# A change to a kernel

A Trainium2 kernel in raw Bass. Each change is traced through the code before it is run; then its result is given, and at the end why.

## The inputs

From the reference program:

~~~python
D_MODEL = 1024
BATCH = 1
SEQ = 256
DEPTH = 2
D_MIX = D_MODEL
HG_HEADS = 4
HG_DK = 64
HG_DV = 64
HG_QK = HG_HEADS * HG_DK
HG_W = HG_HEADS * HG_DV
GD_HEADS = 4
GD_DK = 128
GD_DV = 128
GD_QK = GD_HEADS * GD_DK
GD_W = GD_HEADS * GD_DV
RG_W = D_MIX - HG_W - GD_W
RG_BLOCKS = 4
RG_BD = RG_W // RG_BLOCKS
RG_C = 8.0
CONV_W = 4
D_FF = 2816
CHUNK = 64
EPS = 1e-6
SPLIT_SIZES = (HG_QK, HG_QK, HG_W, HG_W, GD_QK, GD_QK, GD_W, GD_W, GD_HEADS, GD_HEADS, RG_W, RG_W)
SPLIT_POINTS = tuple(int(p) for p in np.cumsum(SPLIT_SIZES)[:-1])
N_IN = int(sum(SPLIT_SIZES))
DEPTH_2 = 1
PLE_DIM = 256
RET_HEADS = 4
RET_QK_DIM = 256
RET_V_DIM = 512
RET_CHUNK = 128
RET_ROPE_BASE = 10000.0
DIL_GROUPS = ((128, 1), (512, 4), (2048, 16))
DIL_SLOTS = 8
DIL_HEAD_DIM = 64
DIL_BLOCK = 128
ROPE_THETA = 500000.0
ROPE_DIM = DIL_HEAD_DIM // 4
D_FF_2 = 4 * D_MODEL
RET_QK_W = RET_HEADS * RET_QK_DIM
RET_V_W = RET_HEADS * RET_V_DIM
DIL_HEADS = len(DIL_GROUPS) * DIL_SLOTS
def setup_inputs(seed=0):
    out = dict(first_inputs(seed))
    for name, value in second_inputs(seed + 1).items():
        if name != "x":
            out[name + "_2"] = value
    return out
def setup_inputs(seed=0):
    import zlib
    import numpy as np
    out = dict(_drawn_inputs(seed))
    spreads = {}
    factors = {'hg_norm_w': 4.696,
     'gd_norm_w': 3.373,
     'rg_br': 6.645,
     'rg_bi': 4.56,
     'norm_ffn2': 3.65,
     'b_gate_2': 8.0,
     'g_post_mix_2': 4.082,
     'g_pre_mlp_2': 12.963,
     'g_post_mlp_2': 19.656,
     'g_pre_ple_2': 33.549,
     'b_ple_gate_2': 64.0,
     'g_post_ple_2': 25.806}
    for name, (base, spread) in spreads.items():
        noise = np.random.default_rng([zlib.crc32(name.encode()), seed]).standard_normal(out[name].shape)
        drawn = base * np.exp(spread * noise) if base else spread * noise
        out[name] = jnp.asarray(drawn.astype(out[name].dtype))
    for name, factor in factors.items():
        out[name] = (out[name] * factor).astype(out[name].dtype)
    return out
~~~

## The kernel

This version passes the check below. Parts that the changes do not touch are left out, as marked.

~~~python
from contextlib import ExitStack
import numpy as np
import concourse.bass as bass
from concourse import mybir
ALU = mybir.AluOpType
ACT = mybir.ActivationFunctionType
AX = mybir.AxisListType
F32 = mybir.dt.float32
F32R = mybir.dt.float32r
I32 = mybir.dt.int32
P = 128
T = 256
NT = T // P
D = 1024
KD = D // P
# ... lines 16 to 18 left out
PANEL = KD * PC
EPS = 1e-6
LEVELS = [64, 32, 16, 8, 4, 2, 1]
HG_H, HG_D = 4, 64
GD_H, GD_D = 4, 128
HP = P // 2
GATES0 = 4 * 256 + 4 * 512
RGX0 = GATES0 + 2 * GD_H
RET_H, RET_QK, RET_V = 4, 256, 512
DIL_G, DIL_S, DIL_D = 3, 8, 64
DIL_HALF = DIL_D // 4 // 2
# ... lines 30 to 35 stand in the diff
        ("gd_norm_w", 2), ("gd_conv_w", 96), ("rg_conv_w", 16), ("rg_conv_b", 4), ("rg_br", 4),
        ("rg_bi", 4), ("rg_lambda", 4), ("dt_rows", 2), ("a_log_rows", 2)]
COL_AT = {}
NCOL = 0
for _name, _n in COLS:
    COL_AT[_name] = NCOL
    NCOL += _n
CONSTS = [("ident", P), ("head_ones", P), ("half_ident", HP),
# ... lines 44 to 89 left out
def build(nc, ap, out, stop_at=None):
    ctx = ExitStack()
    with ctx:
        def sb(name, shape, dt=F32):
            return ctx.enter_context(nc.sbuf_tensor(name, shape, dt))
        sems = {}
        def sem(name):
            if name not in sems:
                sems[name] = ctx.enter_context(nc.semaphore(name))
            return sems[name]
        raw = sb("raw", [P, RAW_SLOTS, PANEL])
        w_hi = sb("w_hi", [P, SPLIT_SLOTS, PANEL], F32R)
        w_lo = sb("w_lo", [P, SPLIT_SLOTS, PANEL], F32R)
# ... lines 103 to 105 left out
        op_lo = sb("op_lo", [P, OP_SLOTS, 2 * T], F32R)
        x = sb("x", [P, KD, T])
        u32 = sb("u32", [P, KD, T])
        sq = sb("sq", [P, KD, T])
        act_t = sb("act_t", [P, 2, 2 * T])
        hid = sb("hid", [P, 2, 2 * T])
        rstd = sb("rstd", [P, T])
# ... lines 113 to 121 left out
        acc = ctx.enter_context(nc.psum_tensor("acc", [P, KD * T], F32))
        colb = ctx.enter_context(nc.psum_tensor("colb", [P, 3, 2 * T], F32))
        aux = ctx.enter_context(nc.psum_tensor("aux", [P, 2 * T], F32))
        bank = [acc[:, 512 * i:512 * i + 512] for i in range(4)]
# ... lines 126 to 128 left out
        def c(name, i=0, n=1, rows=P):
            o = COL_AT[name] + i
            return cols[0:rows, o:o + n]
# ... lines 132 to 134 left out
        ident, ones, head_ones = k("ident", 0, P), one_row[:, :], k("head_ones", 0, P)
# ... lines 136 to 144 left out
        def bc(v, axis, n):
            s = list(v.shape)
            s.insert(axis, n)
            return v.unsqueeze(axis).broadcast_to(s)
# ... lines 149 to 219 left out
        schedule, panels, ops = [], [], []
        bank_users = []
        n_col = n_act = n_dve = n_row = 0
        count = {"norm": 0, "fill": 0, "x": 0, "normed": 0, "group": 0}
        early = [0, None]
        fresh = [False]
        n_scaled = [0]
        acc_reader = [None]
        def panel(src, kt, ncols, kind, xop, ready, **more):
            nonlocal n_col, n_act, n_dve, n_row
            r = dict(p=len(panels), src=src, kt=kt, nc=ncols, kind=kind, xop=xop, ready=ready, **more)
            if kind != "row" and early[0]:
                n_scaled[0] += 1
                r.update(xop=g_op(early[1]["ops"]), ready=[], gained=count["fill"] if early[0] == EARLY else None, scaled=n_scaled[0],
                         norm=count["norm"], fill=early[1], half=EARLY - early[0])
# ... lines 235 to 253 left out
        def wide(w, c0, ready, dst):
            nonlocal n_col, n_act
            for half in range(2):
                get = (lambda kk, half=half: u_op(4 * half + kk))
                r = dict(p=len(panels), src=w[:, 4 * half:4 * half + 4, c0:c0 + 2 * PC], kt=KD // 2, nc=2 * PC, kind="W",
                         xop=get, ready=ready, half=half, c=n_col, by="act", dst=dst)
# ... lines 260 to 279 left out
        def step(name, **more):
            schedule.append((name, dict(panel=len(panels), nx=count["x"], op=len(ops), **more)))
        def g_op(n_ops):
            def get(kk):
                return tuple(gained_chunk(t, n_ops, kk // 2)[:, kk % 2, :] for t in (op_hi, op_lo))
            return get
        def u_op(kk):
            return u_hi[:, kk, :], u_lo[:, kk, :]
        def fill(**more):
            count["fill"] += 1
            early[0] = EARLY
            early[1] = dict(n=count["fill"], panel=len(panels), ops=len(ops), **more)
# ... lines 292 to 298 stand in the diff
            n = norm_sum("x", "fill", gain=gain, at=at)
            f = fill(norm=n, gain=gain, at=at)
            return f
        def x_update(kind, **more):
            count["x"] += 1
            step("x_update", kind=kind, group=count["group"], **more)
            if kind in ("half", "whole"):
                acc_reader[0] = ("x_updated", 4 * count["x"])
            if kind == "post":
# ... lines 308 to 313 left out
        def op_tiles(r):
            def get(kk):
                s = r["r"] % OP_SLOTS
                return op_hi[:, s, T * kk:T * kk + T], op_lo[:, s, T * kk:T * kk + T]
# ... lines 318 to 320 left out
        def row_gemm_panel(w, i, r, first, last, base=None, woven=False):
            if r is not None:
                ready = [("op_ready", r["r"] + 1)]
                r["panel"] = len(panels)
                get = op_tiles(r)
            else:
                ready = base[0]
                get = (lambda kk, i=i: base[1](2 * i + kk))
            if first and acc_reader[0]:
                ready = ready + [acc_reader[0]]
# ... lines 331 to 357 left out
        def mixer(l):
            f = pre_norm("norm_mix", KD * l)
            w = kpn(ap["w_in"][l])
            ready = [("u_ready", 4 * f)]
# ... lines 362 to 445 left out
        def second_block():
# ... lines 447 to 564 left out
            for i in range(4):
                e = panel(kpn(ap["w_ple_gate_2"][0])[:, :, i * PC:(i + 1) * PC], KD, PC, "A", u_op,
                          [("u_ready", 4 * f)], by="act",
                          evac=("gate_bias", gate_t[:, 2 * i:2 * i + 2, :], "b_ple_gate_2", 2 * i, None))["n"]
            step("ple", evac=e)
            n = norm_sum("gated")
            x_update("post_gated", norm=n, gain="g_post_ple_2")
        if stop_at in (None, "first", "mix2", "mlp2"):
            second_block()
# ... lines 574 to 579 stand in the diff
        def col_bank_free(eng, n):
            by, done = bank_users[n]
            eng.wait_ge(sem(f"{by}_evac"), done)
        def bank_done(eng, r, b):
            if b < 3:
                eng.wait_ge(sem("acc_bank"), 3 * (r["group"] - 1) + b + 1)
            else:
                eng.wait_ge(sem("panel_used"), r["panel"])
# ... lines 588 to 595 left out
        def angles(eng, link, ang, turns, o, part, shift_turns, shift):
            magic = 12582912.0
            tt, ts = eng.tensor_tensor, eng.tensor_scalar
# ... lines 599 to 612 left out
        def _(sp):
# ... lines 614 to 617 left out
            for what, r in schedule:
                if what == "panel":
# ... lines 620 to 623 left out
                    if p >= RAW_SLOTS:
                        sp.wait_ge(sem("w_hi_ready"), p - RAW_SLOTS + 1)
                        sp.wait_ge(sem("w_lo_ready"), p - RAW_SLOTS + 1)
                    dst = raw[:, p % RAW_SLOTS, 0:r["kt"] * r["nc"]].rearrange("p (k n) -> p k n", k=r["kt"])
                    sp.dma_start(dst, r["src"]).then_inc(sem(f"raw_loaded{p % RAW_SLOTS}"), 16)
# ... lines 629 to 632 left out
        def _(pool):
            chain = [0]
            tt, ts = pool.tensor_tensor, pool.tensor_scalar
            def link(ins):
                chain[0] += 1
                ins.then_inc(sem("pool_chain"), 1)
                pool.wait_ge(sem("pool_chain"), chain[0])
            def gate_rows(r):
                pool.wait_ge(sem("gates_rcp"), r["l"] + 1)
                log1p(pool, link, gt[5], gt[4], gt[6], gt[7])
                ts(gt[5], gt[5], 1.0, None, ALU.mult).then_inc(sem("gates_log1p"), 1)
# ... lines 644 to 666 left out
            def rope(r):
                pool.wait_ge(sem("ret_sincos"), 1)
                pool.wait_ge(sem("act_evac"), r["evac"])
# ... lines 670 to 693 left out
            run = {"gate_rows": gate_rows, "rg_scan": rg_scan, "ret_tables": ret_tables, "rope": rope, "dil_tables": dil_tables,
# ... lines 695 to 699 left out
        def _(pe):
            def mm(o, a, b, start=True, stop=True):
                return pe.matmul(o, a, b, start=start, stop=stop, skip_group_check=True)
            def row_part(r, part):
                wh = split_view(w_hi, r).rearrange("p (k n) -> p k n", k=r["kt"])
                wl = split_view(w_lo, r).rearrange("p (k n) -> p k n", k=r["kt"])
                op_ready = dict(r["ready"]).get("op_ready")
                if part == 1:
                    pe.wait_ge(sem("w_lo_ready"), r["p"] + 1)
                if part == 2 and op_ready:
                    pe.wait_ge(sem("op_ready"), op_ready)
                for kk in range(r["kt"]):
                    xh, xl = r["xop"](kk)
                    for m in range(KD):
# ... lines 714 to 719 stand in the diff
                for name, v in r["ready"]:
# ... lines 721 to 727 stand in the diff
                wh = split_view(w_hi, r).rearrange("p (k n) -> p k n", k=r["kt"])
                wl = split_view(w_lo, r).rearrange("p (k n) -> p k n", k=r["kt"])
                if r["kind"] == "row" and r["last"]:
                    pe.wait_ge(sem("w_lo_ready"), p + 1)
                    if op_ready:
                        pe.wait_ge(sem("op_ready"), op_ready)
                    for b in range(4):
                        for kk in range(r["kt"]):
                            xh, xl = r["xop"](kk)
                            for m in (2 * b, 2 * b + 1):
                                o, m_ = acc[:, T * m:T * m + T], slice(P * m, P * m + P)
# ... lines 739 to 746 stand in the diff
                    for part in range(1 if r["woven"] else 3):
                        last = row_part(r, part)
                    if r["woven"]:
                        return
                elif r["kind"] == "P":
                    pe.wait_ge(sem("w_lo_ready"), p + 1)
                    pe.wait_ge(sem("op_ready"), op_ready)
                    for i, o in enumerate([colb[:, (r["c"] + i) % 3, :] for i in range(3)] + [aux[:, :]]):
                        if i < 3:
                            col_bank_free(pe, r["c"] + i - 3)
                        else:
                            pe.wait_ge(sem("rstd_ready"), r["norm"])
                        for m in range(2):
                            for kk in range(2):
                                xh, xl = r["xop"](kk)
# ... lines 762 to 764 left out
                        if i < 3:
                            last.then_inc(sem("p_bank"), 1)
                elif r["kind"] == "W":
                    for ms in ((0, 1),) if r["half"] == 0 else ((0,), (1,)):
                        for part in range(3):
                            if part == 2:
                                pe.wait_ge(sem("w_lo_ready"), p + 1)
                            for m in ms:
                                if r["half"] == 0 and part == 0:
                                    col_bank_free(pe, r["c"] + m - 3)
                                o, m_ = colb[:, (r["c"] + m) % 3, :], slice(P * m, P * m + P)
                                for kk in range(r["kt"]):
                                    xh, xl = r["xop"](kk)
                                    last = mm(o, (xh, xl, xh)[part][:, m_], (wh, wh, wl)[part][:, kk, :],
                                              r["half"] == 0 and part == 0 and kk == 0,
                                              r["half"] == 1 and part == 2 and kk == r["kt"] - 1)
# ... lines 781 to 807 stand in the diff
                last.then_inc(sem("norm_parts"), 1)
            def parts_sum(r):
                pe.wait_ge(sem("parts_copied"), r["fill"]["n"] - 1)
                mm(aux[:, T:2 * T], ones, rstd[:, :]).then_inc(sem("norm_summed"), 1)
            def norm_sum(r):
                if r["next"] == "fill" and r["n"] > 1:
# ... lines 814 to 819 stand in the diff
                    last = mm(aux[:, 0:T], ones, sq[:, kk, :], kk == 0, kk == KD - 1)
                last.then_inc(sem("norm_summed"), 1)
            def gd_ss(r):
                l = r["l"]
                pe.wait_ge(sem("gd_sq"), 4 * l + 4)
                for i in range(8):
                    last = mm(acc[:, T * i:T * i + T], ones, sq[:, i, :])
# ... lines 827 to 857 left out
            def gd_x0(r):
                l = r["l"]
                for j in range(NT):
                    pe.wait_ge(sem("gd_x"), 2 * l + j + 1)
                    for h in range(GD_H):
                        for b in halves:
                            at = slice(HP * h, HP * h + HP)
                            last = mm(bank[j][b, at], xx[b, j, 1, at], ident[b, b])
                    last.then_inc(sem("gd_x0"), 1)
            def gd_y(r):
                l, i = r["l"], r["i"]
                for j in range(NT):
# ... lines 870 to 872 left out
                    for h in range(GD_H):
                        at = slice(HP * h, HP * h + HP)
# ... lines 875 to 880 left out
            def gd_z(r):
                l, i = r["l"], r["i"]
                for j in range(NT):
# ... lines 884 to 888 left out
                    for h in range(GD_H):
                        at, at2 = slice(HP * h, HP * h + HP), slice(HP * (4 + h), HP * (5 + h))
# ... lines 891 to 899 left out
            def hg_level(r):
                l, n = r["l"], r["n"]
                if n == 0:
                    pe.wait_ge(sem("act_evac"), r["evac"])
# ... lines 904 to 913 left out
                for i in range(4 if n else 0):
                    ch, at, o = i // 2, P * (i % 2), slice(HP * i, HP * i + HP)
# ... lines 916 to 950 left out
                        last.then_inc(sem("panel_used"), 1)
# ... lines 952 to 992 left out
                    pe.wait_ge(sem("act_evac"), r["evac"])
# ... lines 994 to 1027 left out
            def dil(r):
                pe.wait_ge(sem("dil_turn_copied"), 12)
                pe.wait_ge(sem("act_evac"), r["evac"])
# ... lines 1031 to 1050 left out
                def values(a):
# ... lines 1052 to 1054 left out
                    for j in range(NT):
                        at = 2 * DIL_D * (a % 4) + DIL_D * j
# ... lines 1057 to 1083 left out
            run = {"panel": gemm, "norm_sum": norm_sum, "gd_ss": gd_ss, "rg_gates": rg_gates,
# ... lines 1085 to 1092 left out
        def _(act):
            chain = [0]
            def link(ins):
                chain[0] += 1
                ins.then_inc(sem("act_chain"), 1)
                act.wait_ge(sem("act_chain"), chain[0])
            def split_hi(r):
                p = r["p"]
                act.wait_ge(sem(f"raw_loaded{p % RAW_SLOTS}"), 16 * (p // RAW_SLOTS + 1))
                if p >= SPLIT_SLOTS:
                    act.wait_ge(sem("panel_used"), p - SPLIT_SLOTS + 1)
                act.activation(split_view(w_hi, r), raw[:, p % RAW_SLOTS, 0:r["kt"] * r["nc"]], ACT.Copy)\
                    .then_inc(sem("w_hi_ready"), 1)
            n_hi = [0]
            def split_hi_to(p):
                while n_hi[0] <= min(p, n_panels - 1):
                    split_hi(panels[n_hi[0]])
                    n_hi[0] += 1
# ... lines 1111 to 1115 left out
            def wide_out(r):
# ... lines 1117 to 1121 left out
                for m in range(NT):
                    if m == 0:
                        act.wait_ge(sem("wide_first"), n_wide[0])
                    else:
                        act.wait_ge(sem("panel_used"), r["p"] + 1)
                    act.activation(r["dst"][:, m, :], colb[:, (r["c"] + m) % 3, :], ACT.Copy).then_inc(sem("act_evac"), 1)
            def panel(r):
                split_hi_to(r["p"] + 1)
                if r.get("scaled"):
                    split_hi_to(r["p"] + 2)
                    if r["half"] == 0:
                        fill(r["fill"])
                if r["kind"] == "W":
# ... lines 1135 to 1147 stand in the diff
                if r.get("scaled"):
                    act.wait_ge(sem("scaled"), r["scaled"])
                else:
                    act.wait_ge(sem("panel_used"), r["p"] + 1)
                src = colb[:, r["c"] % 3, :]
                src2 = src.rearrange("p (a b) -> p a b", b=T)
                what = r["evac"]
                if what[0] == "silu_h":
                    act_t_free(what[1])
# ... lines 1157 to 1160 left out
                elif what[0] == "tap":
                    act.activation(what[1], src2, ACT.Copy)
                    for t in range(2):
                        ins = act.activation(what[2][:, t, :], src2[:, t, :], ACT.Copy, scale=c("gd_conv_w", what[3] + t))
                elif what[0] == "gate_bias":
                    if what[4] is not None and what[4] >= 2:
                        act.wait_ge(sem("ya_gated"), what[4] - 1)
                    for m in range(2):
                        dst = what[1] if len(what[1].shape) == 3 else what[1].rearrange("p (a b) -> p a b", b=T)
                        ins = act.activation(dst[:, m, :], src2[:, m, :], ACT.Sigmoid, bias=c(what[2], what[3] + m))
                else:
# ... lines 1172 to 1177 stand in the diff
                link(act.activation(o, s, ACT.Ln, bias=bias_eps, scale=scale))
                return act.activation(o, o, ACT.Exp, scale=-0.5, bias=b2)
            def norm_sum(r):
                def chunk(b):
                    if r["x"] == 0:
                        act.wait_ge(sem(f"x_loaded{b}"), 16)
                        act.wait_ge(sem("cols_loaded"), 16)
                    else:
                        act.wait_ge(sem("x_updated"), 4 * (r["x"] - 1) + b + 1)
                def high(b):
                    chunk(b)
                    if b == 3:
                        act.wait_ge(sem("panel_used"), r["panel"])
# ... lines 1191 to 1193 left out
                    ins.then_inc(sem("g_hi_ready"), 1)
                def square(b):
                    s = slice(2 * b, 2 * b + 2)
                    if r["src"] == "x":
                        chunk(b)
                        src = x[:, s, :]
                    elif r["src"] == "acc":
                        bank_done(act, r, b)
                        src = bank[b].rearrange("p (a t) -> p a t", t=T)
                    else:
# ... lines 1204 to 1209 stand in the diff
                        if r["next"] == "fill":
                            high(b)
                    if r["next"] == "fill":
                        split_hi_to(r["panel"])
                    ln_exp_tables()
                    act.wait_ge(sem("norm_summed"), r["n"])
# ... lines 1216 to 1221 stand in the diff
                split_hi_to(r["panel"] + 1)
                for b in (1, 2, 3):
                    square(b)
                ln_exp_tables()
                split_hi_to(r["panel"] + 2)
                act.wait_ge(sem("norm_parts"), r["fill"])
                act.activation(rstd[:, :], aux[:, 0:T], ACT.Copy).then_inc(sem("parts_copied"), 1)
                act.wait_ge(sem("norm_summed"), r["n"])
                rstd_from(rstd[:, :], aux[:, T:2 * T], 1.0 / (32 * D)).then_inc(sem("rstd_ready"), 1)
            def fill(r):
                for i in range(4):
                    act.wait_ge(sem("u32_ready"), 4 * (r["n"] - 1) + i + 1)
                    act.activation(u_hi[:, 2 * i:2 * i + 2, :], u32[:, 2 * i:2 * i + 2, :], ACT.Copy)\
                        .then_inc(sem("u_hi_ready"), 1)
            def op_hi_(r):
# ... lines 1237 to 1239 left out
                if r["r"] >= OP_SLOTS:
                    act.wait_ge(sem("panel_used"), ops[r["r"] - OP_SLOTS]["panel"] + 1)
                src = r["src"]
                if isinstance(src, tuple):
                    src = u32[:, 2 * src[1]:2 * src[1] + 2, :].rearrange("p a b -> p (a b)")
                act.activation(op_hi[:, r["r"] % OP_SLOTS, :], src, ACT.Copy).then_inc(sem("op_hi_ready"), 1)
# ... lines 1246 to 1250 left out
            def gate_rows(r):
# ... lines 1252 to 1256 left out
            def gd_conv(r):
# ... lines 1258 to 1261 left out
                if i < 4:
                    act.wait_ge(sem("gd_silu"), 6 * l + i + 1)
                    act.activation(sq[:, s, :], qkv[:, s, :], ACT.Square).then_inc(sem("gd_sq"), 1)
            def gd_ss(r):
# ... lines 1266 to 1269 left out
                act.activation(flat, acc[:, :], ACT.Ln, bias=bias_eps).then_inc(sem("gd_ss_read"), 1)
# ... lines 1271 to 1309 left out
            def gd_reset(l, j):
                yl4 = yl[:, j, :].rearrange("p (h t) -> p h t", t=HP)
                act.activation(yl4, bc(k("half_ident", 0, HP), 1, 4), ACT.Copy).then_inc(sem("gd_reset"), 1)
# ... lines 1313 to 1342 left out
            def hg_out(r):
# ... lines 1344 to 1351 left out
                for n in range(3):
                    act.wait_ge(sem("gd_turned"), 3 * l + n + 1)
                    dst = vtok[:, n, :] if n < 2 else ktok.rearrange("p a b -> p (a b)")
                    act.activation(dst, aux[:, :], ACT.Copy).then_inc(sem("gd_tok"), 1)
            def gd_chunks(r):
                l = r["l"]
                act.wait_ge(sem("hg_sum"), l + 1)
                rstd_from(hrs, tail(l)[1], 1.0 / HG_D).then_inc(sem("hg_rstd"), 1)
                act.wait_ge(sem("gd_state"), l + 1)
                act.activation(st.rearrange("p a b -> p (a b)"), tail(l)[0], ACT.Copy).then_inc(sem("gd_state_copied"), 1)
            def gd_norm(r):
                l = r["l"]
                for i in range(2):
                    s = slice(2 * i, 2 * i + 2)
                    act.wait_ge(sem("gd_o"), 2 * l + i + 1)
                    src = tail(l)[(2, 0)[i]].rearrange("p (a t) -> p a t", t=T)
                    act.activation(sq[:, 4 + 2 * i:6 + 2 * i, :], src, ACT.Square).then_inc(sem("gd_osq"), 1)
# ... lines 1369 to 1377 left out
            def ret_values(r):
# ... lines 1379 to 1382 left out
                if h >= 2:
                    act.wait_ge(sem("op_ready"), r["op"] - 2)
                link(act.activation(ry[h % 2].rearrange("p a b -> p (a b)"), colb[:, 0:2, :].rearrange("p a b -> p (a b)"), ACT.Copy))
                act.activation(sq[:, 0:4, :], ry[h % 2], ACT.Square).then_inc(sem("ret_sq"), 1)
            def ret_norm(r):
# ... lines 1388 to 1391 left out
                rstd_from(rstd[:, :], colb[:, 2, 0:T], 1.0 / RET_V).then_inc(sem("ret_r_ready"), 1)
# ... lines 1393 to 1395 left out
            def dil_turn(r):
                i = r["i"]
                act.wait_ge(sem("dil_turned"), i + 1)
                dst = (qt if i < 6 else kt_)[:, 2 * (i % 6):2 * (i % 6) + 2, :]
                act.activation(dst, aux[:, :].rearrange("p (a b) -> p a b", b=T), ACT.Copy).then_inc(sem("dil_turn_copied"), 1)
            def dil(r):
                def weights(a):
                    act.wait_ge(sem("dil_max"), a + 1)
                    d = ds_[a % 4]
                    for j in range(NT):
                        at, n = (0, 3 * P) if j == 0 else (3 * P, 6 * P)
# ... lines 1407 to 1421 left out
            run = {"panel": panel, "norm_sum": norm_sum, "op_hi": op_hi_, "setup": setup, "gate_rows": gate_rows,
# ... lines 1423 to 1432 left out
        def _(dve):
            chain = [0]
            def link(ins):
                chain[0] += 1
                ins.then_inc(sem("dve_chain"), 1)
                dve.wait_ge(sem("dve_chain"), chain[0])
            normed = [0]
            tt, ts, stt = dve.tensor_tensor, dve.tensor_scalar, dve.scalar_tensor_tensor
            def split_lo(r):
                p = r["p"]
                dve.wait_ge(sem("w_hi_ready"), p + 1)
# ... lines 1444 to 1451 stand in the diff
                split_lo_to(r["p"] + (0 if r.get("next_later") else 1))
                if r.get("scaled") and r["half"] == 0:
                    split_lo_to(r["p"] + 2)
                    fill(r["fill"])
                if r["kind"] in ("row", "W", "P"):
                    return
                src = colb[:, r["c"] % 3, :]
                if r.get("scaled"):
                    dve.wait_ge(sem("rstd_ready"), r["norm"])
                if r.get("scaled") or r["by"] == "dve":
                    dve.wait_ge(sem("panel_used"), r["p"] + 1)
                if r.get("scaled"):
                    s = src[:, 0:T * max(r["nc"] // P, 1)].rearrange("p (a t) -> p a t", t=T)
                    tt(s, s, bc(rstd[:, :], 1, r["nc"] // P), ALU.mult).then_inc(sem("scaled"), 1)
# ... lines 1466 to 1470 left out
                what = r["evac"]
                if what[0] == "h":
                    n = what[1]
                    dve.wait_ge(sem("act_evac"), what[2])
                    if n >= 2:
                        dve.wait_ge(sem("op_hi_ready"), n - 1)
                        dve.wait_ge(sem("op_ready"), n - 1)
                    tt(hid[:, n % 2, :], act_t[:, n % 2, :], src, ALU.mult).then_inc(sem("dve_evac"), 1)
                else:
                    dve.tensor_copy(what[1], src[0:what[3], 0:T]).then_inc(sem("dve_evac"), 1)
                    dve.wait_ge(sem("dve_evac"), r["n"])
            def relu2(r):
                dve.wait_ge(sem("act_evac"), r["evac"])
                n = r["r"]
                dve.wait_ge(sem("op_hi_ready"), n - 1)
                dve.wait_ge(sem("op_ready"), n - 1)
                tt(hid[:, n % 2, :], act_t[:, n % 2, :], act_t[:, n % 2, :], ALU.mult).then_inc(sem("hid_ready"), 1)
            def op_lo_(r):
                r = r["r"]
                dve.wait_ge(sem("op_hi_ready"), r["r"] + 1)
                src = r["src"]
                if isinstance(src, tuple):
                    src = u32[:, 2 * src[1]:2 * src[1] + 2, :].rearrange("p a b -> p (a b)")
                s = r["r"] % OP_SLOTS
                tt(op_lo[:, s, :], src, op_hi[:, s, :].bitcast(F32), ALU.subtract).then_inc(sem("op_ready"), 1)
            def g_lo_(r, b):
                dve.wait_ge(sem("g_hi_ready"), 4 * (r["n"] - 1) + b + 1)
                hi, lo = gained_chunk(op_hi, r["op"], b), gained_chunk(op_lo, r["op"], b)
                for t in range(2):
                    ins = stt(lo[:, t, :], x[:, 2 * b + t, :], c(r["gain"], r["at"] + 2 * b + t), hi[:, t, :].bitcast(F32),
                              ALU.mult, ALU.subtract)
                ins.then_inc(sem("gained"), 1)
            def gained(r):
                for b in range(4):
                    if r["nx"] == 0:
                        dve.wait_ge(sem(f"x_loaded{b}"), 16)
                        g_lo_(r, b)
# ... lines 1508 to 1515 stand in the diff
            def fill(r):
                dve.wait_ge(sem("rstd_ready"), r["norm"])
                dve.wait_ge(sem("panel_used"), r["panel"])
                for i in range(4):
                    for kk in (2 * i, 2 * i + 1):
                        ins = stt(u32[:, kk, :], x[:, kk, :], c(r["gain"], r["at"] + kk), rstd[:, :], ALU.mult, ALU.mult)
                    ins.then_inc(sem("u32_ready"), 1)
                for i in range(4):
                    dve.wait_ge(sem("u_hi_ready"), 4 * (r["n"] - 1) + i + 1)
# ... lines 1525 to 1530 stand in the diff
                    if r["kind"] in ("half", "whole"):
                        bank_done(dve, r, b)
                        ins = stt(x[:, s, :], bank[b].rearrange("p (a t) -> p a t", t=T),
                                  0.5 if r["kind"] == "half" else 1.0, x[:, s, :], ALU.mult, ALU.add)
                    elif r["kind"] == "final":
                        for i in (2 * b, 2 * b + 1):
# ... lines 1537 to 1551 stand in the diff
                        ins = stt(u32[:, i, :], gate_t[:, i, :], c(r["gain"], i), rstd[:, :], ALU.mult, ALU.mult)
                    link(ins)
                update[0] = chunk
                if not r["gained"]:
                    for b in range(4):
                        chunk(b)
            def setup(r):
                lam = c("rg_lambda", 0, 4)
                link(ts(small[:, 36:40], lam, -1.0, None, ALU.mult))
# ... lines 1561 to 1583 left out
            def gate_rows(r):
# ... lines 1585 to 1588 left out
                ts(g[2], g[0], c("dt_rows", l, 1, 8), None, ALU.add).then_inc(sem("gates_z"), 1)
# ... lines 1590 to 1593 left out
            def gate_cum(r):
# ... lines 1595 to 1605 left out
                stt(gates_c[:, :], g[1], k("sel_beta", 0, 1, 8), g[7], ALU.mult, ALU.add).then_inc(sem("gates_ready"), 1)
# ... lines 1607 to 1630 left out
            def rg_conv(r):
                l = r["l"]
                dve.wait_ge(sem("act_evac"), r["evac"])
                conv("rg_xc", xc, rg_in, lambda tap, t: c("rg_conv_w", 8 * l + 2 * tap + t), range(4), lambda t: c("rg_conv_b", 2 * l + t))
            def gd_conv(r):
                l, i = r["l"], r["i"]
                dve.wait_ge(sem("act_evac"), r["evac"])
# ... lines 1638 to 1652 left out
                dve.wait_ge(sem("act_evac"), r["evac"])
# ... lines 1654 to 1691 left out
                dve.wait_ge(sem("act_evac"), r["evac"])
# ... lines 1693 to 1699 left out
                dve.wait_ge(sem("act_evac"), r["evac"])
# ... lines 1701 to 1784 left out
                    dve.wait_ge(sem("act_evac"), r["evac"])
# ... lines 1786 to 1803 left out
            def ya_(r):
                dve.wait_ge(sem("panel_used"), r["panel"])
                dve.tensor_copy(ya.rearrange("p a b -> p (a b)"), acc[:, :]).then_inc(sem("ya_ready"), 1)
                dve.wait_ge(sem("ya_ready"), 1)
            def dil_rope(r):
                i = r["i"]
                dve.wait_ge(sem("dil_sincos"), 1)
                dve.wait_ge(sem("act_evac"), r["evac"])
# ... lines 1812 to 1825 left out
            def dil(r):
# ... lines 1827 to 1837 left out
                for p in range(DIL_S // 2):
                    for u in range(3):
                        i = 3 * p + u
                        dve.wait_ge(sem("dil_scores"), i + 1)
                        for par in range(2):
                            if p >= 2 and u == 0:
                                dve.wait_ge(sem("dil_p_turned"), 2 * (p - 2) + par + 1)
                            n, at = sum(v[3] for v in dil_units[u]), dil_units[u][0][4]
# ... lines 1846 to 1849 left out
                    for a in (2 * p, 2 * p + 1):
# ... lines 1851 to 1853 left out
                        ts(dneg[:, 2 * a:2 * a + 2], dmax[:, 2 * a:2 * a + 2], -1.0, None, ALU.mult).then_inc(sem("dil_max"), 1)
# ... lines 1855 to 1857 left out
            def dil_end(r):
                dve.wait_ge(sem("dil_o_turned"), 1)
                for i in range(2):
                    dve.tensor_copy(u32[:, 2 * i:2 * i + 2, :].rearrange("p a b -> p (a b)"), bank[i]).then_inc(sem("dil_ot"), 1)
                dve.wait_ge(sem("dil_ot"), 2)
            def gate_ya(r):
                i = r["i"]
                dve.wait_ge(sem("act_evac"), r["evac"])
                s = ya[:, 2 * i:2 * i + 2, :].rearrange("p a b -> p (a b)")
                tt(s, s, act_t[:, i % 2, :], ALU.mult).then_inc(sem("ya_gated"), 1)
            def yb_(r):
                dve.wait_ge(sem("panel_used"), r["panel"])
# ... lines 1870 to 1872 left out
            def mixed(r):
                i = r["i"]
                s = slice(2 * i, 2 * i + 2)
                dve.wait_ge(sem("act_evac"), r["evac"])
# ... lines 1877 to 1879 left out
                if i < 2:
                    dve.wait_ge(sem("op_hi_ready"), r["dil_op"])
                    dve.wait_ge(sem("op_ready"), r["dil_op"])
                tt(u32[:, s, :], yb[:, s, :], ya[:, s, :], ALU.add).then_inc(sem("mixed_ready"), 1)
            def ple(r):
                dve.wait_ge(sem("act_evac"), r["evac"])
                for b in range(4):
# ... lines 1887 to 1893 stand in the diff
                   "ret_scores": ret_scores, "ret_norm": ret_norm, "ya": ya_,
                   "dil_rope": dil_rope, "dil": dil, "gate_ya": gate_ya, "mixed": mixed, "yb": yb_, "dil_end": dil_end,
                   "ple": ple, "relu2": relu2, "setup": setup, "setup_rest": setup_rest, "gate_rcp": gate_rcp,
                   "gate_cum": gate_cum}
            dve.memset(bias_eps, EPS)
            dve.memset(bias_lndk, float(np.log(GD_D ** -0.5)))
            dve.memset(one_row[:, :], 1.0).then_inc(sem("ones_set"), 1)
            dve.wait_ge(sem("cols_loaded"), 16)
            for what, r in schedule:
# ... lines 1903 to 1945 left out
~~~

## The check

Each version is built for the chip and then run in the instruction-level simulator with its race detector on. The run must end, and the outputs must be finite and agree with the reference within bounds. A version can fail by a data race, a semaphore race, a deadlock, NaN or inf, wrong values, a read of memory that it has not written, or a refusal by the build. The simulator fills memory that was never written with NaN and refuses most reads of bytes that still belong to an earlier tile. The race detector takes semaphore waits and drains, with what follows from them, as order. Queue order serves between TensorE's matmuls and transposes, except in the row-tile case below; on another engine it does not order a compute instruction's write after an earlier compute instruction's read, whatever the distance. It also counts as data races, when nothing orders them, two engines on one PSUM bank and 32-partition quadrant, reads included; two matmuls from different row tiles of one tiling mode into one bank and quadrant; and two Pool instructions in which different Q7 cores both read or both write the same 16 partitions, the cores being counted from each operand's start partition. A wait on an engine's compute instruction covers its earlier compute instructions. Most reads of SBUF or PSUM bytes last written under another tensor's name are refused, padding included.

## Change 1, to the kernel above

~~~diff
--- before.py
+++ after.py
@@ -30,6 +30,7 @@
 RAW_SLOTS, SPLIT_SLOTS, OP_SLOTS = 3, 2, 4
 AHEAD = ("gd_ss", "spread")
 EARLY = 2
+SUM_LAG = {"acc": 1, "x": 2}
 COLS = [("norm_ffn1", 16), ("norm_mix", 16), ("norm_ffn2", 16), ("norm_final", 8), ("g_pre_mix_2", 8),
         ("g_post_mix_2", 8), ("g_pre_mlp_2", 8), ("g_post_mlp_2", 8), ("g_pre_ple_2", 8),
         ("g_post_ple_2", 8), ("b_gate_2", 16), ("b_ple_gate_2", 8), ("hg_lb", 4), ("hg_norm_w", 2),
@@ -292,7 +293,7 @@
             return count["fill"]
         def norm_sum(src, next_="x_update", **more):
             count["norm"] += 1
-            step("norm_sum", n=count["norm"], src=src, x=count["x"], group=count["group"], next=next_, fill=count["fill"], **more)
+            step("norm_sum", n=count["norm"], src=src, x=count["x"], group=count["group"], next=next_, fill=count["fill"], inside=0, **more)
             return count["norm"]
         def pre_norm(gain, at):
             step("gained", gain=gain, at=at, n=count["fill"] + 1)
@@ -574,6 +575,28 @@
         for i, (what, r) in enumerate(schedule):
             if what == "x_update":
                 r["gained"] = next((w for w, _ in schedule[i + 1:] if w in ("gained", "norm_sum")), None) == "gained"
+        n_inside, last_row, last_x = 0, None, None
+        for what, r in schedule:
+            if what == "x_update":
+                last_x = r
+            if what == "panel":
+                if r["kind"] == "row" and r["last"]:
+                    last_row = r
+                    r["sums"] = None
+                if r.get("gained") and last_x and last_x["kind"] not in ("half", "whole"):
+                    before = panels[r["p"] - 1]
+                    r["by_chunk"] = True
+                    if before["kind"] != "P":
+                        r["pair"] = panels[r["p"] + 1]
+                        r["pair"]["paired"] = True
+            if what == "norm_sum":
+                last_sum = r
+            if what == "x_update" and r["kind"] == "post":
+                r["sums"] = last_sum
+            if what == "norm_sum" and r["next"] == "x_update" and r["src"] in SUM_LAG:
+                n_inside += 1
+                r["inside"] = n_inside
+                last_row["sums"] = r
         n_x, n_panels = count["x"], len(panels)
         def split_view(t, r):
             return t[:, r["p"] % SPLIT_SLOTS, 0:r["kt"] * r["nc"]]
@@ -714,6 +737,31 @@
                         last = mm(acc[:, T * m:T * m + T], (wh, wl, wh)[part][:, kk, P * m:P * m + P], (xh, xh, xl)[part],
                                   r["first"] and part == 0 and kk == 0 and m % 2 == 0, False)
                 return last
+            def col_part(r, part, b, stop=False):
+                w = split_view((w_hi, w_hi, w_lo)[part], r).rearrange("p (k n) -> p k n", k=r["kt"])
+                u_ready = dict(r["ready"]).get("u_ready")
+                if part == 2 and b == 0:
+                    pe.wait_ge(sem("w_lo_ready"), r["p"] + 1)
+                if part == 1 and b == 1 and r.get("half") == 1 and r["norm"] > 1:
+                    parts_sum(r)
+                if r.get("gained") and part < 2:
+                    pe.wait_ge(sem(("g_hi_ready", "gained")[part]), 4 * (r["gained"] - 1) + b + 1)
+                if u_ready and part < 2:
+                    pe.wait_ge(sem(("u_hi_ready", "u_ready")[part]), u_ready - 3 + b)
+                for kk in (2 * b, 2 * b + 1):
+                    xh, xl = r["xop"](kk)
+                    xo = (xh, xl, xh)[part]
+                    for m in range(max(r["nc"] // P, 1)):
+                        o, m_ = colb[:, r["c"] % 3, T * m:T * m + T], slice(P * m, P * m + P)
+                        pair = (w[:, kk, m_], xo) if r["kind"] == "A" else (xo[:, m_], w[:, kk, :])
+                        last = mm(o, *pair, part == 0 and kk == 0 and m == 0, stop and kk == 2 * b + 1)
+                return last
+            def strips(r, b):
+                pe.wait_ge(sem("sq_ready"), 4 * (r["n"] - 1) + b + 1)
+                for kk in (2 * b, 2 * b + 1):
+                    g = slice(32 * (kk % 4), 32 * (kk % 4) + 32)
+                    last = mm(aux[g, 0:T], ones[:, 0:32], sq[:, kk, :], kk < 4, kk >= 2)
+                return last
             def gemm(r):
                 p = r["p"]
                 late = ("u_ready", "op_ready")
@@ -721,7 +769,7 @@
                     if name not in late:
                         pe.wait_ge(sem(name), v)
                 ready = dict(r["ready"])
-                u_ready, op_ready = ready.get("u_ready"), ready.get("op_ready")
+                op_ready = ready.get("op_ready")
                 if r["kind"] not in ("row", "W", "P") and r["c"] >= 3:
                     col_bank_free(pe, r["c"] - 3)
                 pe.wait_ge(sem("w_hi_ready"), p + 1)
@@ -739,8 +787,10 @@
                                 mm(o, wh[:, kk, m_], xh, r["first"] and kk == 0 and m % 2 == 0, False)
                                 mm(o, wh[:, kk, m_], xl, False, False)
                                 last = mm(o, wl[:, kk, m_], xh, False, kk == r["kt"] - 1)
-                        if b < 3:
-                            last.then_inc(sem("acc_bank"), 1)
+                        last.then_inc(sem("acc_bank" if b < 3 else "panel_used"), 1)
+                        if r["sums"] and SUM_LAG[r["sums"]["src"]] <= b < 3:
+                            strips(r["sums"], b - SUM_LAG[r["sums"]["src"]])
+                    return
                 elif r["kind"] == "row":
                     if op_ready:
                         pe.wait_ge(sem("op_hi_ready"), op_ready)
@@ -781,27 +831,30 @@
                         if ms == (0,):
                             last.then_inc(sem("wide_first"), 1)
                 else:
-                    for part in (0, 2, 1) if r.get("gained") or r.get("fresh") else (0, 1, 2):
-                        if part == 2:
-                            pe.wait_ge(sem("w_lo_ready"), p + 1)
-                        for kk in range(r["kt"]):
-                            xh, xl = r["xop"](kk)
-                            if part == 1 and kk == 2 and r.get("half") == 1 and r["norm"] > 1:
-                                parts_sum(r)
-                            if kk % 2 == 0 and r.get("gained") and part < 2:
-                                pe.wait_ge(sem(("g_hi_ready", "gained")[part]), 4 * (r["gained"] - 1) + kk // 2 + 1)
-                            if kk % 2 == 0 and u_ready and part < 2:
-                                pe.wait_ge(sem(("u_hi_ready", "u_ready")[part]), u_ready - 3 + kk // 2)
-                            w, xo = (wh, wh, wl)[part][:, kk, :], (xh, xl, xh)[part]
-                            for m in range(max(r["nc"] // P, 1)):
-                                o, m_ = colb[:, r["c"] % 3, T * m:T * m + T], slice(P * m, P * m + P)
-                                pair = (w[:, m_], xo) if r["kind"] == "A" else (xo[:, m_], w)
-                                last = mm(o, *pair, part == 0 and kk == 0 and m == 0, part > 0 and kk == r["kt"] - 1)
+                    if r.get("by_chunk"):
+                        for b in range(4):
+                            col_part(r, 0, b)
+                            col_part(r, 2, b)
+                            if r.get("pair"):
+                                if b == 0:
+                                    col_bank_free(pe, r["pair"]["c"] - 3)
+                                    pe.wait_ge(sem("w_hi_ready"), p + 2)
+                                col_part(r["pair"], 0, b)
+                        order = (1,)
+                    elif r.get("paired"):
+                        order = (1, 2)
+                    else:
+                        order = (0, 2, 1) if r.get("gained") or r.get("fresh") else (0, 1, 2)
+                    for part in order:
+                        for b in range(r["kt"] // 2):
+                            last = col_part(r, part, b, part == order[-1] and b == r["kt"] // 2 - 1)
                 last.then_inc(sem("panel_used"), 1)
                 if r.get("gained") and r["norm"] > 1:
                     parts(r)
             def parts(r):
                 pe.wait_ge(sem("sq_ready"), 4 * r["norm"])
+                if panels[r["p"] - 1]["kind"] == "P":
+                    pe.wait_ge(sem("act_evac"), panels[r["p"] - 1]["n"])
                 for kk in range(KD):
                     g = slice(32 * (kk % 4), 32 * (kk % 4) + 32)
                     last = mm(aux[g, 0:T], ones[:, 0:32], sq[:, kk, :], kk < 4, kk >= 4)
@@ -814,6 +867,17 @@
                     return
                 if r["n"] == 1:
                     pe.wait_ge(sem("ones_set"), 1)
+                if r["inside"]:
+                    for b in range(3 - SUM_LAG[r["src"]], 3):
+                        last = strips(r, b)
+                    last.then_inc(sem("sum_parts"), 1)
+                    pe.wait_ge(sem("sum_copied"), r["inside"])
+                    mm(aux[:, T:2 * T], ones, rstd[:, :], True, False)
+                    pe.wait_ge(sem("sq_ready"), 4 * r["n"])
+                    for kk in (6, 7):
+                        last = mm(aux[:, T:2 * T], ones, sq[:, kk, :], False, kk == 7)
+                    last.then_inc(sem("norm_summed"), 1)
+                    return
                 for kk in range(KD):
                     if kk % 2 == 0:
                         pe.wait_ge(sem("sq_ready"), 4 * (r["n"] - 1) + kk // 2 + 1)
@@ -1135,13 +1199,10 @@
                     wide_out(r)
                     return
                 if r["kind"] == "P":
-                    for i in range(4):
-                        if i < 3:
-                            act.wait_ge(sem("p_bank"), i + 1)
-                        else:
-                            act.wait_ge(sem("panel_used"), r["p"] + 1)
+                    for i in range(3):
+                        act.wait_ge(sem("p_bank"), i + 1)
                         act.activation(r["dst"][:, 2 * i:2 * i + 2, :].rearrange("p a b -> p (a b)"),
-                                       colb[:, (r["c"] + i) % 3, :] if i < 3 else aux[:, :], ACT.Copy).then_inc(sem("act_evac"), 1)
+                                       colb[:, (r["c"] + i) % 3, :], ACT.Copy).then_inc(sem("act_evac"), 1)
                     return
                 if r["kind"] == "row" or r["by"] != "act":
                     return
@@ -1172,6 +1233,9 @@
                     fn = {"copy": ACT.Copy, "gelu": ACT.Gelu_apprx_tanh, "sigmoid": ACT.Sigmoid, "silu": ACT.Silu}[what[0]]
                     ins = act.activation(what[1], src2, fn)
                 ins.then_inc(sem("act_evac"), 1)
+            def resident_end(r):
+                act.wait_ge(sem("panel_used"), r["p"] + 1)
+                act.activation(r["dst"][:, 6:8, :].rearrange("p a b -> p (a b)"), aux[:, :], ACT.Copy).then_inc(sem("act_evac"), 1)
             def ln_exp_tables():
                 act.preload_act_table_set("natural_log_exp_and_others")
             def rstd_from(o, s, scale, b2=0.0):
@@ -1204,6 +1268,15 @@
                         act.wait_ge(sem("gated_ready"), b + 1)
                         src = gate_t[:, s, :]
                     act.activation(sq[:, s, :], src, ACT.Square).then_inc(sem("sq_ready"), 1)
+                if r["inside"]:
+                    ln_exp_tables()
+                    for b in range(4):
+                        square(b)
+                    act.wait_ge(sem("norm_summed"), r["n"])
+                    rstd_from(rstd[:, :], aux[:, T:2 * T], 1.0 / D).then_inc(sem("rstd_ready"), 1)
+                    if panels[r["panel"]].get("pair"):
+                        split_hi_to(r["panel"] + 1)
+                    return
                 if r["next"] != "fill" or r["n"] == 1:
                     for b in range(4):
                         square(b)
@@ -1216,6 +1289,8 @@
                     rstd_from(rstd[:, :], aux[:, 0:T], 1.0 / D).then_inc(sem("rstd_ready"), 1)
                     return
                 high(0)
+                if panels[r["panel"] - 1]["kind"] == "P":
+                    resident_end(panels[r["panel"] - 1])
                 square(0)
                 for b in (1, 2, 3):
                     high(b)
@@ -1444,8 +1519,8 @@
                 tt(split_view(w_lo, r), raw[:, p % RAW_SLOTS, 0:r["kt"] * r["nc"]],
                    split_view(w_hi, r).bitcast(F32), ALU.subtract).then_inc(sem("w_lo_ready"), 1)
             n_lo = [0]
-            def split_lo_to(p):
-                while n_lo[0] <= min(p, n_panels - 1) and not panels[n_lo[0]].get("gained"):
+            def split_lo_to(p, gained_too=False):
+                while n_lo[0] <= min(p, n_panels - 1) and (gained_too or not panels[n_lo[0]].get("gained")):
                     split_lo(panels[n_lo[0]])
                     n_lo[0] += 1
             def panel(r):
@@ -1508,8 +1583,7 @@
                     else:
                         update[0](b)
                     if b == (0 if r["nx"] else 3):
-                        split_lo(panels[n_lo[0]])
-                        n_lo[0] += 1
+                        split_lo_to(r["panel"], True)
                 if r["nx"]:
                     for b in range(4):
                         g_lo_(r, b)
@@ -1525,6 +1599,10 @@
                     s = slice(2 * i, 2 * i + 2)
                     tt(u_lo[:, s, :], u32[:, s, :], u_hi[:, s, :].bitcast(F32), ALU.subtract).then_inc(sem("u_ready"), 1)
             update = [None]
+            def norm_sum(r):
+                if r["inside"]:
+                    dve.wait_ge(sem("sum_parts"), r["inside"])
+                    ts(rstd[:, :], aux[:, 0:T], 1.0 / 32, None, ALU.mult).then_inc(sem("sum_copied"), 1)
             def x_update(r):
                 def chunk(b):
                     s = slice(2 * b, 2 * b + 2)
@@ -1537,15 +1615,23 @@
                             ins = stt(x[:, i, :], x[:, i, :], c("norm_final", i), rstd[:, :], ALU.mult, ALU.mult)
                     else:
                         if r["kind"] == "post":
-                            for i in (2 * b, 2 * b + 1):
-                                ins = stt(u32[:, i, :], acc[:, T * i:T * i + T], c(r["gain"], i), rstd[:, :], ALU.mult, ALU.mult)
-                            normed[0] += 1
-                            ins.then_inc(sem("acc_normed"), 1)
-                            dve.wait_ge(sem("acc_normed"), normed[0])
+                            dve.wait_ge(sem("acc_normed"), at + b + 1)
+                            link(tt(u32[:, s, :], u32[:, s, :], bc(rstd[:, :], 1, 2), ALU.mult))
                         ins = tt(x[:, s, :], x[:, s, :], u32[:, s, :], ALU.add)
                     ins.then_inc(sem("x_updated"), 1)
                     dve.wait_ge(sem("x_updated"), 4 * (r["nx"] - 1) + b + 1)
+                at = normed[0]
+                if r["kind"] == "post":
+                    normed[0] += 4
+                    for i in range(KD):
+                        if i % 2 == 0:
+                            bank_done(dve, r["sums"], i // 2)
+                        ins = ts(u32[:, i, :], acc[:, T * i:T * i + T], c(r["gain"], i), None, ALU.mult)
+                        if i % 2:
+                            ins.then_inc(sem("acc_normed"), 1)
                 if r["kind"] not in ("half", "whole"):
+                    if r["gained"] and panels[r["panel"] - 1]["kind"] != "P":
+                        split_lo_to(r["panel"], True)
                     dve.wait_ge(sem("rstd_ready"), r["norm"])
                 if r["kind"] == "post_gated":
                     for i in range(KD):
@@ -1887,7 +1973,7 @@
                     g = gate_t[:, 2 * b:2 * b + 2, :].rearrange("p a b -> p (a b)")
                     tt(g, g, ple_e[:, 2 * b:2 * b + 2, :].rearrange("p a b -> p (a b)"), ALU.mult)\
                         .then_inc(sem("gated_ready"), 1)
-            run = {"panel": panel, "op_lo": op_lo_, "gained": gained, "x_update": x_update, "gate_rows": gate_rows,
+            run = {"panel": panel, "norm_sum": norm_sum, "op_lo": op_lo_, "gained": gained, "x_update": x_update, "gate_rows": gate_rows,
                    "rg_conv": rg_conv, "gd_conv": gd_conv, "gd_ss": gd_ss, "rg_scan": rg_scan, "rg_end": rg_end,
                    "spread": spread, "gd_scores": gd_scores, "gd_y": gd_y, "hg_log": hg_log, "hg_cum": hg_cum, "hg_first": hg_first, "split_ahead": split_ahead, "hg_exponents": hg_exponents,
                    "hg_level": hg_level, "hg_out": hg_out, "gd_chunks": gd_chunks, "gd_out": gd_out,
~~~

### Trace

1. Hunks in order.
   - `SUM_LAG`: a constant, acc 1 and x 2.
   - `norm_sum` step: gains `inside=0`.
   - Schedule pass: sets `sums`, `by_chunk`, `pair`, `paired`, `inside`.
   - PE `col_part` and `strips`: write `colb` and `aux[g, 0:T]`; `strips` waits on `sq_ready`.
   - `gemm` last row panel: `panel_used` is incremented inside the loop, strips are woven in, then it returns.
   - `gemm` column panels: `by_chunk`, pair and paired orders.
   - `parts`: waits on `act_evac` after a P panel.
   - PE `norm_sum` inside: `sum_parts`, `sum_copied`, `norm_summed`.
   - ACT: the P evacuation loses its fourth copy, which moves to `resident_end`; `norm_sum` gains an inside branch.
   - DVE: `split_lo_to(p, gained_too)`, `norm_sum`, and `x_update` with early `u32` writes and `acc_normed`.

2. Last row panel. Before, b < 3 incremented `acc_bank` and the common `last.then_inc(sem("panel_used"), 1)` served b = 3. Now b = 3 increments `panel_used` directly and returns. Per panel that is three `acc_bank` and one `panel_used`, the same counts. The skipped tail, `if r.get("gained")`, concerns only column panels. The strips come after the increment, and a strip result is not covered by `panel_used`. Closed on counts.

3. Strips with src "acc", lag 1: b = 1 gives `strips(.,0)` and b = 2 gives `strips(.,1)`. Then `norm_sum` runs `range(3 - 1, 3)`, which is chunk 2. With src "x", lag 2: b = 2 gives chunk 0, and the later range(1,3) gives chunks 1 and 2. Chunk 3 (kk 6, 7) is summed directly by `for kk in (6, 7)`. All eight are covered.
   - Groups: chunk 0 has kk 0, 1 in g 0, 1 with start True. Chunk 1 has kk 2, 3 in g 2, 3 with start True and stop True. Chunk 2 has kk 4, 5 in g 0, 1 with start False and stop True. Each quadrant starts once.
   - The strip is `ones[:, 0:32]`, so each quadrant's 32 rows hold the same sum. `ones` times `rstd` then sums 32 copies, and DVE scales by 1/32. Chunk 3 adds unscaled, and the final scale is 1/D. The values agree.

4. Does `start` in `aux[:, T:2*T]` clear bits that are still needed? The Trainium skill's PSUM page says `first_mm` clears the whole 2 KiB bank on the quadrants written. The strips in columns 0:T finish before that start, and the data stay. Then `ones, rstd` with start, and kk 6, 7 accumulate. Correct.

5. The inside sum on `aux` as two engines see it. PE strips write `aux`; DVE waits `sum_parts`, reads `aux[:, 0:T]`, increments `sum_copied`; PE waits `sum_copied` before writing `aux` again. ACT reads `aux[:, T:2T]` after `norm_summed`. Could early strips meet an earlier reader of `aux`? Strips wait `sq_ready` from ACT squares of this norm, and ACT issues them after its earlier `aux` reads. A wait on an engine's compute instruction covers its earlier compute instructions. DVE reads of `aux` include the previous inside copies, which `sum_copied` already ordered for PE. Closed for ACT and for these DVE copies.

6. DVE writes `rstd` in `norm_sum`. Earlier readers of `rstd` include DVE's own `scaled`, `fill` and `x_update` multiplies, plus PE `parts_sum`. The check does not order a compute instruction's write after an earlier compute instruction's read on one engine other than TensorE by queue.
   - The PE strips wait `sq_ready`, from ACT squares that for src "x" follow `x_updated`, which is DVE. For src "acc" they follow `bank_done`, that is PE's matmuls, which need `op_ready` from DVE and so on. So `sum_parts` comes after later DVE instructions, which cover the earlier `rstd` reads. Ordered.
   - ACT's write of `rstd` after `norm_summed` follows PE's read of it in the same instruction chain. Ordered.

7. ACT `sq` writes: who still reads `sq`? Earlier PE readers include the previous norm's matmuls. For src "acc", `bank_done` waits `acc_bank`, a PE increment issued after those matmuls. For src "x" with inside, the `square(b)` chunk wait is `x_updated`. For "half"/"whole" updates that follows `bank_done`, hence PE; it also covers earlier PE readers. Closed.

8. Does the woven strip deadlock for src "x"? At b = 2 PE waits `sq_ready` for chunk 0, which needs `x_updated` chunk 0, which needs `acc_bank` for b = 0. That was issued before. But which `x_update` precedes a `norm_sum("x")` whose next is "x_update"? That is the final norm: row gemm, x_update "half", norm_sum, x_update "final". ACT must reach `norm_sum` without waiting on PE's last panel: ACT's `panel` for a row panel does `split_hi_to(r["p"] + 1)`, and splitting p+1 waits `panel_used` ≥ (p+1) - 2 + 1 = p, the panels before p. That holds. DVE `panel` does `split_lo_to(p + 1)`, and `split_lo` waits `w_hi_ready`. Its release of `w_lo` slots is in a left-out line, in the same style. p+1 reuses the slot of p-1, done. Closed.

9. For src "acc" with a "post" update: PE at b = 1 waits `sq_ready` of chunk 0, ACT waits `acc_bank`, satisfied. ACT then does squares 1, 2 and 3, the last waiting `panel_used` ≥ `r["panel"]`, which is the panel count and includes the last row panel. Fine.
   ACT reads bank b while PE works on banks b+1 onward. Now DVE in `x_update` reads `acc` with `bank_done(dve, r["sums"], b)`. Two engines on one PSUM bank, reads included, count as a race. ACT `square(b)` reads bank b and DVE `ts(u32..., acc[...])` reads bank b: what orders them?

10. DVE order in the schedule: `norm_sum` comes before `x_update`. DVE's `norm_sum` waits `sum_parts`, whose strips waited `sq_ready` 4(n-1)+3, so ACT squares of banks 0, 1 and 2 are done. For bank 3, DVE waits `panel_used`, and ACT square(3) waits the same. Nothing in `bank_done` waits `sq_ready` 4n. DVE's reads of i = 6, 7 follow its reads of banks 0 to 2, with no semaphore from ACT in between. The `rstd_ready` wait comes after the loop.
    Is there another link? Conversely, ACT could be ordered after DVE only by a DVE semaphore; ACT square(3) waits only `panel_used`. So what is left is the time between them and nothing else: ACT square(3) and DVE `ts` on bank 3 are unordered.

11. Could `sum_parts` imply square(3)? Its `last` is `strips(r, 2)`, which waits `4 * (r["n"] - 1) + 3`. In `norm_sum`, `pe.wait_ge(sem("sq_ready"), 4 * r["n"])` stands after `sum_copied`, so after DVE's copy. DVE proceeds past its own copy with no return wait. `bank_done` is printed in full: for b = 3 it waits only `panel_used`. However, is the `post` sum src "acc" always? `r["sums"] = last_sum`; post reads `acc` and norm "acc" matches. The race on acc bank 3, all quadrants, is real on the printed lines.
    In time: square(3) starts when `panel_used` arrives or after square(2). DVE needs the chunk 2 strips, its copy, then six `ts` before bank 3. So ACT very likely finishes first in time, yet a detector that takes only waits and drains as order still reports it.

12. Does the old code hold such an order? There DVE read `acc` only after `rstd_ready`, and so after all squares. That wait now stands behind the reads, so the change removed the only ordering.

13. Remaining places.
    - `u32` early writes: earlier readers are ACT's `u_hi` and `op_hi` copies, and PE's progress through the row panels covers those.
    - `resident_end`: `aux` is read after `panel_used`, and `parts` waits `act_evac` for it. ACT calls it after `high(0)`, which does not wait on `parts`. No cycle is seen.
    - Paired panel: `(0)` is done early and `(1, 2)` later, with the start on part 0, so the sums are complete. The pair's `w_hi` is split by ACT's `split_hi_to(r["panel"] + 1)`, which waits `panel_used` of p-1. Closed.

14. Weighing: the values and counts hold. The bank 3 read pair, ACT `square(3)` against DVE's early gain multiply, has no wait between its parties on any schedule. It is met at the first "post" update. The forecast is a data race of the PSUM bank kind.

Verdict before the run: it fails with a data race (chance of passing: 14 in 100).

### Result

The version failed with a data race.

~~~text
PsumBankConflict: PSUM bank conflict (core 0): DVE READ(acc) and the earlier Activation READ(acc) both use PSUM bank 3, partitions 0-31, and nothing orders them: the earlier instruction is Activation instruction #822 and engine DVE is only synchronized with Activation instructions through #821.
Prior Instruction I-18861 : ACT Activation wait:S[panel_used]>=234 out=[dt.float32@sq_set+1536:[[2048, 128], [1, 512]]] in=[dt.float32@acc_set+1536:[[2048, 128], [1, 512]], 0, 1, 0] func=ActivationFunctionType.Square  update:S[sq_ready]++1
Current Instruction I-21340 : DVE TensorScalarPtr wait:S[panel_used]>=234 out=[dt.float32@u32_set+1536:[[2048, 128], [1, 256]]] in=[dt.float32@acc_set+1536:[[2048, 128], [1, 256]], dt.float32@cols_set+70:[[268, 128], [1, 1]]] op0=AluOpType.mult reverse0=False op1=AluOpType.bypass reverse1=False apply_transpose=False is_tensor_scalar_addr=False is_scalar_tensor_tensor=False is_tensor_tensor_scan=False negate_second_output=False 
~~~

## Trying a fix

Steps 10 to 12 found this: DVE I-21340 reads `acc` bank 3 after `panel_used` 234, synchronized with Activation only through #821, while the square is #822 (I-18861). The early multiply needs its bank's `sq_ready`; other `acc` readers of the change need no such wait.

~~~diff
--- before.py
+++ after.py
@@ -1627,4 +1627,5 @@
                         if i % 2 == 0:
                             bank_done(dve, r["sums"], i // 2)
+                            dve.wait_ge(sem("sq_ready"), 4 * (r["sums"]["n"] - 1) + i // 2 + 1)
                         ins = ts(u32[:, i, :], acc[:, T * i:T * i + T], c(r["gain"], i), None, ALU.mult)
                         if i % 2:
~~~

The wait for bank 3 is `4 * n`, the count after `square(3)`, so the two reads become ordered; `acc_normed` then also covers that square for later matmuls. No cycle arises: ACT's four squares need only PE's row panel, and DVE has already given `sum_copied`. No semaphore gains an increment. The main risk is a second fault hidden behind this one, in the paired panels or in left-out readers of `u32` and `aux`. Chance of passing: 80 in 100.

The patched version passed the check.

The run confirms the cause and shows no second fault; the patched version was not run on a chip. The patch cures the fault and keeps the early multiplies. It gives up the overlap of DVE's read of bank 3 with ACT's square, which the check forbids. For banks 0 to 2 the wait repeats order that `sum_parts` gives, and the `bank_done` call above it is now redundant, since ACT's squares wait for the same increments. What a matmul waits for after a "post" update is set in lines 308 to 313, which are left out, so the try's words on `acc_normed` and later matmuls rest on lines that are not printed.

## Why change 1 failed

The rule is in the stated check: two engines on one PSUM bank and quadrant, reads included, need an order, and a common producer's semaphore gives the two readers none. In the kernel before the change, the reads came after `dve.wait_ge(sem("rstd_ready"), r["norm"])`, which ACT increments after all four squares.

The Trainium skill's PSUM page measures ScalarE-read with VectorE-read in one bank and quadrant raising `PSUM_COLLISION` and mostly wrong data when they overlap. A chip is exposed; whether these two would overlap there is not run.

The trace in hindsight. The forecast was right. Steps 9 to 12 decided it, and the result bears out step 11: DVE's later start does not count as order. Step 12's "the only ordering" holds for bank 3, of which it speaks; the new `sum_parts` orders banks 0 to 2, as step 10 says.

False: step 2, "a strip result is not covered by `panel_used`". The woven strips are issued under `b < 3`, before the b = 3 matmuls that carry the `panel_used` increment, so a wait on it covers them; only the strips issued in `norm_sum` come after it.

False: step 8, that the release of `w_lo` slots "is in a left-out line". `split_lo` is printed whole, its last lines in the diff, and it waits only `w_hi_ready` for its own panel; ACT increments that after its wait on `panel_used` in `split_hi`, so the slot's earlier reads are covered and the step's conclusion stands.

False: step 13's list of the earlier `u32` readers, which leaves out DVE's own reads in `fill`, `op_lo_` and the add to `x`; queue order alone does not put a later DVE write after them. The patched version keeps the early writes and passed the same check, so the step's conclusion stands. None of these slips touches the verdict. The trace named no second fault.

To carry over. When an access to a PSUM bank is moved ahead of a wait, list the other engines' accesses to the same bank and quadrant, reads included, and check for each that some remaining wait or drain still puts one before the other, bank by bank; being released by the same producer semaphore does not by itself order two engines with each other.
